# A change to a kernel

A Trainium2 kernel in Tile. Each change is traced through the code before it is run; then its result is given, and at the end why.

## The inputs

From the reference program:

~~~python
D_MODEL = 1024
BATCH = 1
SEQ = 512
DEPTH = 1
MIX_W = D_MODEL
ATT_HEADS = 8
QK_NOPE = 64
QK_ROPE = 32
V_HEAD = 64
ATT_W = ATT_HEADS * V_HEAD
Q_RANK = D_MODEL // 2
KV_RANK = D_MODEL // 4
ROPE_THETA = 10000.0
Q_BLOCK = 128
CONV_CH = MIX_W - ATT_W
CONV_GROUPS = 8
CONV_K = 31
IN_W = Q_RANK + KV_RANK + QK_ROPE + 2 * CONV_CH
PEER_HEADS = 8
PEER_NKEYS = 128
PEER_EXPERTS = PEER_NKEYS * PEER_NKEYS
PEER_TOPK = 16
PEER_DK = 128
PEER_DK_HALF = PEER_DK // 2
PEER_BLOCK = 128
PLE_DIM = 256
EPS = 1e-6
kernel_name = "hymba_mla_conformer_peer_layer"
_drawn_inputs = setup_inputs
def setup_inputs(seed: int = 0) -> dict:
    key = jax.random.key(seed)
    ks = jax.random.split(key, 32)
    f = jnp.float32
    def nrm(k, shape, scale):
        return jax.random.normal(k, shape, f) * scale
    def gain(k, shape):
        return 1.0 + 0.02 * jax.random.normal(k, shape, f)
    L = DEPTH
    x = jax.random.normal(ks[0], (BATCH, SEQ, D_MODEL), f)
    p = jax.random.normal(ks[1], (DEPTH, BATCH, SEQ, PLE_DIM), f)
    offs = jax.random.randint(ks[2], (BATCH, 1), 0, 1024, dtype=jnp.int32)
    positions = offs + jnp.arange(SEQ, dtype=jnp.int32)[None, :]
    return {
        "x": x,
        "p": p,
        "positions": positions,
        "attn_norm": gain(ks[3], (L, D_MODEL)),
        "w_in": nrm(ks[4], (L, D_MODEL, IN_W), D_MODEL ** -0.5),
        "q_norm": gain(ks[5], (L, Q_RANK)),
        "w_uq": nrm(ks[6], (L, Q_RANK, ATT_HEADS * (QK_NOPE + QK_ROPE)), Q_RANK ** -0.5),
        "kv_norm": gain(ks[7], (L, KV_RANK)),
        "w_ukv": nrm(ks[8], (L, KV_RANK, ATT_HEADS * (QK_NOPE + V_HEAD)), KV_RANK ** -0.5),
        "conv_w": nrm(ks[9], (L, CONV_K, CONV_CH), CONV_K ** -0.5),
        "conv_b": nrm(ks[10], (L, CONV_CH), 0.02),
        "conv_ln_g": gain(ks[11], (L, CONV_CH)),
        "conv_ln_b": nrm(ks[12], (L, CONV_CH), 0.02),
        "attn_out_norm": gain(ks[13], (L, ATT_W)),
        "conv_out_norm": gain(ks[14], (L, CONV_CH)),
        "w_out": nrm(ks[15], (L, MIX_W, D_MODEL), MIX_W ** -0.5),
        "ffn_norm": gain(ks[16], (L, D_MODEL)),
        "peer_wq": nrm(ks[17], (L, D_MODEL, PEER_HEADS * PEER_DK), D_MODEL ** -0.5),
        "peer_keys": nrm(ks[18], (L, PEER_HEADS, 2, PEER_NKEYS, PEER_DK_HALF), PEER_DK_HALF ** -0.5),
        "peer_u": nrm(ks[19], (L, PEER_EXPERTS, D_MODEL), D_MODEL ** -0.5),
        "peer_v": nrm(ks[20], (L, PEER_EXPERTS, D_MODEL), (PEER_HEADS ** -0.5)),
        "pl_norm": gain(ks[21], (L, D_MODEL)),
        "pl_gate_w": nrm(ks[22], (L, D_MODEL, D_MODEL), D_MODEL ** -0.5),
        "pl_gate_b": nrm(ks[23], (L, D_MODEL), 0.02),
        "pl_proj": nrm(ks[24], (L, PLE_DIM, D_MODEL), PLE_DIM ** -0.5),
        "final_norm": gain(ks[25], (D_MODEL,)),
    }
def setup_inputs(seed=0):
    import zlib
    import numpy as np
    out = dict(_drawn_inputs(seed))
    spreads = {}
    factors = {'q_norm': 3.568,
     'kv_norm': 2.769,
     'conv_ln_g': 8.748,
     'conv_ln_b': 9.706,
     'attn_out_norm': 11.121,
     'conv_out_norm': 11.647,
     'ffn_norm': 10.704,
     'pl_norm': 64.0,
     'pl_gate_b': 64.0,
     'final_norm': 7.875}
    for name, (base, spread) in spreads.items():
        noise = np.random.default_rng([zlib.crc32(name.encode()), seed]).standard_normal(out[name].shape)
        drawn = base * np.exp(spread * noise) if base else spread * noise
        out[name] = __import__('jax').numpy.asarray(drawn.astype(out[name].dtype))
    for name, factor in factors.items():
        out[name] = (out[name] * factor).astype(out[name].dtype)
    return out
~~~

## The kernel

This version passes the check below. Parts that the changes do not touch are left out, as marked.

~~~python
import math
from contextlib import ExitStack
import concourse.bass as bass
import concourse.tile as tile
from concourse import mybir
from concourse.masks import make_identity
from concourse._compat import with_exitstack
F32 = mybir.dt.float32
F32R = mybir.dt.float32r
BF16 = mybir.dt.bfloat16
F16 = mybir.dt.float16
I32 = mybir.dt.int32
# ... lines 13 to 16 left out
PSUM = bass.MemoryType.PSUM
DRAM = bass.MemoryType.DRAM
P = 128
T = 512
NT = T // P
D = 1024
KD = D // P
QR = 512
KVR = 256
RP = 32
CC = 512
INW = QR + KVR + RP + 2 * CC
NH = 8
DN = 64
DV = 64
DQ = DN + RP
CK = 31
NK = 128
TOPK = 16
NSL = NH * TOPK
PLE = 256
EPS = 1e-6
NCAND = 80
TD = 3 * P
TCH = 16
NTC = TD // TCH
GCH = 8
RING = 17
AHEAD = 2
RBUF = 3
WBUF = 4
EARLY = 66
SPILL = EARLY - 15
GSC = 32768.0
OCH = 8
OG_ACT = 2
GBUF = 4
# ... lines 54 to 61 stand in the diff
         0.10000000149011612, 0.05623413249850273, 0.03162277489900589,
         0.017782794311642647, 0.009999999776482582, 0.005623413249850273,
         0.003162277629598975, 0.0017782794311642647, 0.0010000000474974513,
         0.000562341301701963, 0.0003162277571391314, 0.00017782794020604342]
TWO_PI = [6.28125, 0.00193023681640625, 5.066394805908203e-06, 3.968374517882012e-09]
INV_2PI = 0.15915493667125702
HALF_PI = 1.5707963705062866
MAGIC = 12582912.0
PI_LIM = 3.1415925
PV = {"attn_norm": (0, 8), "q_norm": (8, 4), "kv_norm": (12, 2), "conv_w": (14, 124),
      "conv_b": (138, 4), "mix_norm": (142, 8), "ffn_norm": (150, 8), "pl_norm": (158, 8)}
NPV = 166
@with_exitstack
def hymba_layer(ctx, tc, x, xT, p_t, pos, pvec, conv_ln_g, conv_ln_b, w_in, w_uq, w_ukv, w_out,
                ffn_norm, peer_wq, keys_t, u_tab, u_t, v_tab, gate_w, gate_b, proj_w, final_norm, out):
    nc = tc.nc
    const = ctx.enter_context(tc.tile_pool(name="const", bufs=1))
    stat = ctx.enter_context(tc.tile_pool(name="stat", bufs=4))
    identf = const.tile([P, P], F32, name="identf")
    make_identity(nc, identf)
    identb = const.tile([P, P], BF16, name="identb")
    nc.vector.tensor_copy(identb, identf)
    maskb = const.tile([P, P], BF16, name="maskb")
    nc.gpsimd.memset(maskb, 0.0)
    nc.gpsimd.affine_select(out=maskb, in_=maskb, pattern=[[-1, P]], compare_op=ALU.is_ge,
                            fill=-1e30, base=0, channel_multiplier=1)
    mhalf = const.tile([P, 1], F32, name="mhalf")
    nc.vector.memset(mhalf, -0.5)
    pv = const.tile([P, NPV], F32, name="pv")
    nc.sync.dma_start(pv, pvec)
    pos_i = const.tile([P, NT], I32, name="pos_i")
    nc.sync.dma_start(pos_i, pos)
    def gain(name, k):
        o, n = PV[name]
        return pv[:, o + k:o + k + 1]
    def rsqrt_mean(ss, n, name):
        v = stat.tile([P, 1], F32, name=name + "_v", tag="rs_v")
        nc.vector.tensor_scalar(v, ss, 1.0 / n, EPS, op0=ALU.mult, op1=ALU.add)
        r = stat.tile([P, 1], F32, name=name + "_r", tag=name)
        nc.gpsimd.tensor_tensor(r, v, mhalf, op=ALU.pow)
        return r
    def sumsq(src, width, junk_pool, name):
        ss = stat.tile([P, 1], F32, name=name, tag="ss")
        junk = junk_pool.tile([P, D], BF16, name="junk", tag="junk", bufs=1)
        nc.scalar.activation(junk[:, :width], src, AF.Square, accum_out=ss)
        return ss
    def split_hi(hi, src, g=None):
        if g is None:
            nc.scalar.activation(hi, src, AF.Copy)
        else:
            nc.scalar.activation(hi, src, AF.Copy, scale=g)
    def split_lo(lo, src, hi, g=None):
        nc.vector.scalar_tensor_tensor(lo, src, 1.0 if g is None else g, hi.bitcast(F32),
                                       op0=ALU.mult, op1=ALU.subtract)
    def split(hi, lo, src, g=None):
        split_hi(hi, src, g)
        split_lo(lo, src, hi, g)
    def mm3(ps, lh, ll, rh, rl, first, last):
        nc.tensor.matmul(ps, lh, rh, start=first, stop=False)
        nc.tensor.matmul(ps, lh, rl, start=False, stop=False)
        nc.tensor.matmul(ps, ll, rh, start=False, stop=last)
    mixp = ctx.enter_context(tc.tile_pool(name="mixp", bufs=1))
    wst = ctx.enter_context(tc.tile_pool(name="wst", bufs=RBUF))
    def rows(w, k, c0, c1):
        return w[k * P:(k + 2) * P, c0:c1].rearrange("(i p) n -> p i n", p=P)
    def wpair(srcs, n, gains):
        r = wst.tile([P, 2, 512], F32, name="wr2", tag="wr")
        hi = wst.tile([P, 2, 512], F32R, name="wh2", tag="wh", bufs=WBUF)
        lo = wst.tile([P, 2, 512], F32R, name="wl2", tag="wl", bufs=WBUF)
        o = 0
        for src in srcs:
            w = src.shape[-1]
            nc.sync.dma_start(r[:, :, o:o + w], src)
            o += w
        if gains is None:
            split(hi[:, :, :n], lo[:, :, :n], r[:, :, :n])
        else:
# ... lines 139 to 146 stand in the diff
            return psp.tile([P, 512], F32, name="bank", tag="bank")
        def bank4():
# ... lines 149 to 268 stand in the diff
            else:
                s = tmp.tile([P, NH, RP], F32, name="rsrc", tag="rsrc")
                s = s[:, :heads]
                nc.vector.tensor_scalar(s, src, scale, None, op0=ALU.mult)
            cb = cos_t[:, t:t + 1, :].to_broadcast([P, heads, 16])
            sb = sin_t[:, t:t + 1, :].to_broadcast([P, heads, 16])
            m = tmp.tile([P, NH, 16], F32, name="rm", tag="rm")
            m = m[:, :heads]
            m2 = tmp.tile([P, NH, 16], F32, name="rm2", tag="rm2")
            m2 = m2[:, :heads]
            x1, x2 = s[:, :, 0:16], s[:, :, 16:32]
            nc.vector.tensor_tensor(dst[:, :, 0:16], x1, cb, op=ALU.mult)
            nc.vector.tensor_tensor(m, x2, sb, op=ALU.mult)
            nc.vector.tensor_tensor(dst[:, :, 16:32], x2, cb, op=ALU.mult)
            nc.vector.tensor_tensor(m2, x1, sb, op=ALU.mult)
            nc.vector.tensor_tensor(dst[:, :, 0:16], dst[:, :, 0:16], m, op=ALU.subtract)
            nc.vector.tensor_tensor(dst[:, :, 16:32], dst[:, :, 16:32], m2, op=ALU.add)
        def tr_heads(src, h0, dst, t):
            pt = bank4()
            for j in range(4):
                nc.tensor.transpose(pt[:DQ, j], src[:, j], identf)
            nc.scalar.activation(dst[:DQ, h0:h0 + 4, t * P:(t + 1) * P], pt[:DQ], AF.Copy)
        kT = mid.tile([P, NH, T], F32, name="kT", tag="xh")
        vhl = mid.tile([P, NT, NH, 2, DV], F32R, name="vhl")
# ... lines 293 to 322 stand in the diff
        def tr_split(src, hi, lo, t):
            pt = bank4()
            for c in range(4):
                nc.tensor.transpose(pt[:, c], src[:, c * P:(c + 1) * P], identf)
            split(hi[:, :, t * P:(t + 1) * P], lo[:, :, t * P:(t + 1) * P], pt)
        lng = mid.tile([P, CC], F32, name="lng")
        lnb = mid.tile([P, CC], F32, name="lnb")
        nc.sync.dma_start(lng, conv_ln_g.partition_broadcast(P))
        nc.sync.dma_start(lnb, conv_ln_b.partition_broadcast(P))
        def conv_branch(t):
            ct = bank4()
            for c in range(4):
                nc.tensor.transpose(ct[:, c], cacc[:, c, t * P:(t + 1) * P], identf)
            cf = ct.rearrange("p a b -> p (a b)")
            bs = stat.tile([P, 6], F32, name="bs", tag="bs")
            nc.vector.bn_stats(bs, cf)
            ba = stat.tile([P, 2], F32, name="ba", tag="ba")
# ... lines 340 to 350 stand in the diff
            rc = rsqrt_mean(sumsq(cn, CC, tmp, "ssc"), 4 * CC, "rc")
            yield
            nc.vector.tensor_scalar(cn, cn, rc, 0.5, op0=ALU.mult, op1=ALU.mult)
            yield
            tr_split(cn, mixh[:, 4:8], mixl[:, 4:8], t)
        atts = {}
        def att_scores(t, h):
            nk = (t + 1) * P
            sp = bank()
            nc.tensor.matmul(sp[:, :nk], qT[:DQ, h, t * P:(t + 1) * P], kT[:DQ, h, :nk], start=True, stop=False)
            nc.tensor.matmul(sp[:, t * P:nk], identb, maskb, start=False, stop=True)
            mx = stat.tile([P, 1], F32, name="mx", tag="mx")
            nc.vector.tensor_reduce(mx, sp[:, :nk], axis=AX.X, op=ALU.max)
            nc.vector.tensor_scalar(mx, mx, -scale, None, op0=ALU.mult)
            pr = tmp.tile([P, 512], F32, name="prob", tag="f512", bufs=4)
            sm = stat.tile([P, 1], F32, name="sm", tag="sm")
            nc.scalar.activation(pr[:, :nk], sp[:, :nk], AF.Exp, bias=mx, scale=scale, accum_out=sm)
            rs = stat.tile([P, 1], F32, name="rs", tag="rs", bufs=6)
            nc.vector.reciprocal(rs, sm)
            return pr, rs
        def att_transpose(t, h, pr):
            pt = bank4()
            for j in range(t + 1):
                nc.tensor.transpose(pt[:, j], pr[:, j * P:(j + 1) * P], identf)
            ph = tmp.tile([P, 4, P], F32R, name="ph", tag="ph", bufs=3)
            pl = tmp.tile([P, 4, P], F32R, name="pl", tag="pl", bufs=3)
# ... lines 377 to 384 stand in the diff
                nc.tensor.matmul(av.rearrange("p a d -> p (a d)"), ph[:, j],
                                 vhl[:, j, h].rearrange("p a d -> p (a d)"), start=j == 0, stop=False)
                nc.tensor.matmul(av[:, 0], pl[:, j], vhl[:, j, h, 0], start=False, stop=j == t)
            nc.scalar.activation(att[:, h], av[:, 0], AF.Copy, scale=rs)
            nc.vector.scalar_tensor_tensor(att[:, h], av[:, 1], rs, att[:, h], op0=ALU.mult, op1=ALU.add)
            if h == NH - 1:
# ... lines 391 to 423 stand in the diff
    xnl = mixp.tile([P, KD, T], F32R, name="xnl", tag="mixl")
    dense = ExitStack()
    ps_a = dense.enter_context(tc.tile_pool(name="ps_a", bufs=2, space=PSUM))
    s8 = ExitStack()
    s8p = s8.enter_context(tc.tile_pool(name="s8p", bufs=4, side="right"))
    sc = [s8p.tile([P, 2 * NH, NK], F32, name=f"sc{t}", tag="s8") for t in range(NT)]
    with ExitStack() as fs:
        ps_mm = fs.enter_context(tc.tile_pool(name="ps_mm", bufs=4, space=PSUM))
        ps_tr = fs.enter_context(tc.tile_pool(name="ps_tr", bufs=2, space=PSUM))
        tmp = fs.enter_context(tc.tile_pool(name="tmp", bufs=2))
        mid = fs.enter_context(tc.tile_pool(name="mid", bufs=1))
        h1 = [acc0] + [mid.tile([P, D], F32, name=f"h1_{t}") for t in range(1, NT)]
        for t in range(NT):
            nc.sync.dma_start(h1[t], x[t * P:(t + 1) * P, :])
        for n in range(2):
            cs = slice(n * 512, (n + 1) * 512)
            ps = [ps_mm.tile([P, 512], F32, name="ops", tag="mm") for _ in range(NT)]
            for k2 in range(0, KD, 2):
                hi, lo = wpair([rows(w_out, k2, n * 512, n * 512 + 512)], 512,
                               [gain("mix_norm", k) for k in (k2, k2 + 1)])
                for i in range(2):
                    k = k2 + i
                    for t in range(NT):
                        mm3(ps[t], mixh[:, k, t * P:(t + 1) * P], mixl[:, k, t * P:(t + 1) * P], hi[:, i], lo[:, i],
# ... lines 448 to 471 stand in the diff
            if t:
                nc.sync.dma_start(hd[t], h1[t])
            rf = rsqrt_mean(sumsq(h1[t], D, tmp, "ssf"), D, "rf")
            xt = tmp.tile([P, D], F32, name="xt", tag="xt") if t else xn0
            nc.vector.scalar_tensor_tensor(xt, h1[t], rf, fng, op0=ALU.mult, op1=ALU.mult)
            for g in range(2):
                pt = ps_tr.tile([P, 4, P], F32, name="ttr", tag="tr")
                for c in range(4):
                    nc.tensor.transpose(pt[:, c], xt[:, (g * 4 + c) * P:(g * 4 + c + 1) * P], identf)
                split(xnh[:, g * 4:g * 4 + 4, t * P:(t + 1) * P], xnl[:, g * 4:g * 4 + 4, t * P:(t + 1) * P], pt)
        for g in range(2):
            kraw = mid.tile([P, 4, 2 * NK], F32, name="kraw", tag="kraw")
            nc.vector.memset(kraw, 0.0)
            nc.sync.dma_start(kraw[0:64, :, 0:NK], keys_t[0][:, g * 4:g * 4 + 4])
            nc.sync.dma_start(kraw[64:128, :, NK:], keys_t[1][:, g * 4:g * 4 + 4])
            kbh = mid.tile([P, 4, 2 * NK], F32R, name="kbh", tag="kbh")
            kbl = mid.tile([P, 4, 2 * NK], F32R, name="kbl", tag="kbl")
            split(kbh, kbl, kraw)
            qTh = mid.tile([P, 4, T], F32R, name="pqh", tag="pqh")
            qTl = mid.tile([P, 4, T], F32R, name="pql", tag="pql")
            ps = [ps_mm.tile([P, 512], F32, name="qps", tag="mm") for _ in range(4)]
            for k2 in range(0, KD, 2):
                hi, lo = wpair([rows(peer_wq, k2, g * 512, g * 512 + 512)], 512, None)
                for i in range(2):
                    k = k2 + i
                    for j in range(4):
                        mm3(ps[j], hi[:, i, j * P:(j + 1) * P], lo[:, i, j * P:(j + 1) * P], xnh[:, k], xnl[:, k],
                            k == 0, k == KD - 1)
            for j in range(4):
                split(qTh[:, j], qTl[:, j], ps[j])
            for t in (1, 2, 3, 0):
                for j in range(0, 4, 2):
                    h = g * 4 + j
                    ps = ps_mm.tile([P, 512], F32, name="sps", tag="mm")
                    for i in range(2):
                        mm3(ps[:, i * 256:(i + 1) * 256], qTh[:, j + i, t * P:(t + 1) * P],
                            qTl[:, j + i, t * P:(t + 1) * P], kbh[:, j + i], kbl[:, j + i], True, True)
                    nc.scalar.activation(sc[t][:, 2 * h:2 * h + 4].rearrange("p a n -> p (a n)"), ps, AF.Copy)
    acts = {}
    actp = dense.enter_context(tc.tile_pool(name="actp", bufs=RING))
    ready = {}
    def stage(key, src, shape):
        r = wst.tile(shape, F32, name="tr", tag="wr")
        nc.sync.dma_start(r, src)
        hi = wst.tile(shape, F32R, name="th", tag="wh", bufs=WBUF)
        lo = wst.tile(shape, F32R, name="tl", tag="wl", bufs=WBUF)
# ... lines 518 to 522 left out
    def dense_act(e):
        hi, lo = ready.pop(("A", e))
        ps = ps_a.tile([P, TD], F32, name="aps", tag="a")
# ... lines 526 to 533 left out
    gat = dense.enter_context(tc.tile_pool(name="gat", bufs=GBUF))
    gact = gat.tile([P, NSL], F32, name="gact", bufs=1)
    def gathered():
        for s in range(NSL):
# ... lines 538 to 540 left out
            junk = gat.tile([P, D], BF16, name="gj", tag="gj", bufs=1)
# ... lines 542 to 554 left out
    with ExitStack() as fs:
        ps_g = fs.enter_context(tc.tile_pool(name="ps_g", bufs=4, space=PSUM))
        ps_tr = fs.enter_context(tc.tile_pool(name="ps_tr", bufs=2, space=PSUM))
        tmp = fs.enter_context(tc.tile_pool(name="tmp", bufs=1))
        ohp = fs.enter_context(tc.tile_pool(name="ohp", bufs=2))
        mid = fs.enter_context(tc.tile_pool(name="mid", bufs=1))
# ... lines 561 to 563 left out
        def topk(t):
# ... lines 565 to 640 left out
            pt = ps_tr.tile([P, 4, P], F32, name="str", tag="tr")
# ... lines 642 to 653 left out
            for c in range(P // TCH):
                stg = s8p.tile([P, NK, TCH], F32, name="stg", tag="s8")
                for c0 in range(0, TCH, OCH):
                    cs = slice(c * TCH + c0, c * TCH + c0 + OCH)
# ... lines 658 to 665 left out
                    for q in range(OG_ACT):
                        nc.scalar.activation(og[:, 0, :, q], o2[:, :, q], AF.Copy,
                                             scale=gs[:, cs.start + q:cs.start + q + 1])
# ... lines 669 to 671 left out
                    for q in range(0, OCH, 4):
# ... lines 673 to 676 left out
                        nc.scalar.activation(stg[:, :, c0 + q:c0 + q + 4].rearrange("p n t -> p t n"), gp, AF.Copy,
                                             scale=1.0 / GSC)
# ... lines 679 to 697 left out
        for _ in rt:
            pass
    s8.close()
    with ExitStack() as fs:
# ... lines 702 to 726 left out
        def dense_out(e, first, last):
            hi, lo = ready.pop(("V", e))
            ch, cl = ready.pop(("C", e))
            for b in range(3):
                bs = slice(b * P, (b + 1) * P)
                for n in range(2):
                    cs = slice(n * 512, (n + 1) * 512)
# ... lines 734 to 745 left out
        units = []
# ... lines 747 to 751 left out
        def prep(u):
            kind, i = u
# ... lines 754 to 761 left out
        for j, (kind, i) in enumerate(units):
# ... lines 763 to 770 left out
        for _ in gu:
# ... lines 772 to 779 left out
        def head(t, pool, tag):
# ... lines 781 to 783 left out
            for g in range(2):
                pt = pool.tile([P, 512], F32, name="hst", tag=tag).rearrange("p (a b) -> p a b", a=4)
# ... lines 786 to 791 left out
        def gate_mm(ps, t, k, w):
            hi, lo = w[k // 2]
# ... lines 794 to 803 left out
        for b in range(3):
            for n in range(2):
                cs = slice(n * 512, (n + 1) * 512)
                nc.vector.tensor_tensor(hrow[b + 1][:, cs], vps[b][n], hrow[b + 1][:, cs], op=ALU.add)
        vst.close()
        with ExitStack() as ts:
            ps_t = ts.enter_context(tc.tile_pool(name="ps_t", bufs=6, space=PSUM))
# ... lines 811 to 817 left out
            def finish(t, n, ps):
                cs = slice(n * 512, (n + 1) * 512)
# ... lines 820 to 841 left out
            for t in range(1, NT):
                pl = ps_t.tile([P, 512], F32, name="gpl", tag="t")
# ... lines 844 to 847 left out
def kernel(x, p, positions, attn_norm, w_in, q_norm, w_uq, kv_norm, w_ukv, conv_w, conv_b, conv_ln_g,
# ... lines 849 to 875 left out
    for name, v in ins.items():
        a = A(v)
        arrays["in_" + name] = a
        args.append(nc.dram_tensor("in_" + name, a.shape, mybir.dt.from_np(a.dtype), kind="ExternalInput").ap())
    args.append(nc.dram_tensor("out_y", (T, D), F32, kind="ExternalOutput").ap())
# ... lines 881 to 884 left out
~~~

## The check

Each version is built for the chip and then run in the instruction-level simulator with its race detector on. The run must end, and the outputs must be finite and agree with the reference within bounds. A version can fail by a data race, a semaphore race, a deadlock, NaN or inf, wrong values, a read of memory that it has not written, or a refusal by the build. The simulator fills memory that was never written with NaN and refuses most reads of bytes that still belong to an earlier tile. Tile gives a tile its slot at its first write; tiles of one tag take their slots in the order in which the code first writes them, while other ready work may be reordered; a deadlock over slots is found when the kernel is built.

## Change 1, to the kernel above

~~~diff
--- before.py
+++ after.py
@@ -54,8 +54,12 @@
 G_EARLY = 40
 G_FROM = 20
 N_ROUTE = 231
-CONV_PE = (3,)
-LN_AT = 6
+CONV_PE = (1,)
+TAPS = (9, 7, 7, 0)
+FILL = (2.5, 2.0, 1.5, 1.0)
+LAG_T = 2
+LAG_V = 3
+LN_AT = 24
 W_PAIR = 4.3
 W_SOLO = 1.9
 FREQS = [1.0, 0.5623413324356079, 0.3162277638912201, 0.17782793939113617,
@@ -139,8 +143,11 @@
             for i in range(2):
                 split(hi[:, i, :n], lo[:, i, :n], r[:, i, :n], gains[i])
         return hi, lo
+    dram = ctx.enter_context(tc.tile_pool(name="dram", bufs=1, space=DRAM))
+    ppd = dram.tile([NT, P, D], F32, name="ppd")
     with ExitStack() as fs:
-        psp = fs.enter_context(tc.tile_pool(name="psp", bufs=8, space=PSUM))
+        psp = fs.enter_context(tc.tile_pool(name="psp", bufs=7, space=PSUM))
+        psc = fs.enter_context(tc.tile_pool(name="psc", bufs=1, space=PSUM))
         tmp = fs.enter_context(tc.tile_pool(name="tmp", bufs=2))
         mid = fs.enter_context(tc.tile_pool(name="mid", bufs=1))
         def bank():
@@ -149,120 +156,142 @@
             return bank().rearrange("p (a b) -> p a b", a=4)
         xh = mid.tile([P, KD, T], F32R, name="xh", tag="xh")
         xl = mid.tile([P, KD, T], F32R, name="xl", tag="xl")
+        rx = []
         def load_x(k):
             r = wst.tile([P, 2, 512], F32, name="xraw", tag="wr")
             nc.sync.dma_start(r, rows(xT, k, 0, T))
             for i in range(2):
                 split(xh[:, k + i], xl[:, k + i], r[:, i])
-        rx = []
-        def x_stats():
-            for t in range(NT):
-                xr = tmp.tile([P, D], F32, name="xr", tag="xr", bufs=1)
-                nc.sync.dma_start(xr, x[t * P:(t + 1) * P, :])
-                rx.append(rsqrt_mean(sumsq(xr, D, tmp, f"ssx{t}"), D, f"rx{t}"))
-        def project(w, kn, spans, gname, ah, al, consume, before=None):
+        def x_stats(t):
+            xr = wst.tile([P, D], F32, name="xr", tag="wr")
+            nc.sync.dma_start(xr, x[t * P:(t + 1) * P, :])
+            rx.append(rsqrt_mean(sumsq(xr, D, tmp, f"ssx{t}"), D, f"rx{t}"))
+        waiting = []
+        def flush():
+            while waiting:
+                waiting.pop(0)()
+        def project(w, spans, gname, consume, before=None, after=None):
             n = sum(b - a for a, b in spans)
             ps = [bank() for _ in range(NT)]
-            for k2 in range(0, kn, 2):
+            for k2 in range(0, KD, 2):
                 if before:
                     before(k2)
                 hi, lo = wpair([rows(w, k2, a, b) for a, b in spans], n, [gain(gname, k2), gain(gname, k2 + 1)])
                 for i in range(2):
                     k = k2 + i
                     for t in range(NT):
-                        mm3(ps[t][:, :n], ah[:, k, t * P:(t + 1) * P], al[:, k, t * P:(t + 1) * P],
-                            hi[:, i, :n], lo[:, i, :n], k == 0, k == kn - 1)
-            if before:
-                x_stats()
+                        mm3(ps[t][:, :n], xh[:, k, t * P:(t + 1) * P], xl[:, k, t * P:(t + 1) * P],
+                            hi[:, i, :n], lo[:, i, :n], k == 0, k == KD - 1)
+                flush()
+                if after:
+                    after(k2)
             for t in range(NT):
-                consume(t, ps[t][:, :n])
+                waiting.append(consume(t, ps[t][:, :n]))
+        sin_t = mid.tile([P, NT, 16], F32, name="sin_t")
+        cos_t = mid.tile([P, NT, 16], F32, name="cos_t")
+        def rotary_tables():
+            pos_f = mid.tile([P, NT], F32, name="pos_f")
+            nc.vector.tensor_copy(pos_f, pos_i)
+            ang = mid.tile([P, NT, 16], F32, name="ang")
+            for i in range(16):
+                nc.vector.tensor_scalar(ang[:, :, i], pos_f, FREQS[i], None, op0=ALU.mult)
+            for dst, shift in ((sin_t, 0.0), (cos_t, 0.25)):
+                kt = mid.tile([P, NT, 16], F32, name="kt")
+                nc.vector.tensor_scalar(kt, ang, INV_2PI, shift, op0=ALU.mult, op1=ALU.add)
+                nc.vector.tensor_scalar(kt, kt, MAGIC, None, op0=ALU.add)
+                nc.vector.tensor_scalar(kt, kt, MAGIC, None, op0=ALU.subtract)
+                red = mid.tile([P, NT, 16], F32, name="red")
+                src = ang
+                for c in TWO_PI:
+                    nc.vector.scalar_tensor_tensor(red, kt, -c, src, op0=ALU.mult, op1=ALU.add)
+                    src = red
+                if shift:
+                    nc.vector.tensor_scalar(red, red, HALF_PI, None, op0=ALU.add)
+                nc.vector.tensor_scalar(red, red, PI_LIM, -PI_LIM, op0=ALU.min, op1=ALU.max)
+                nc.scalar.activation(dst, red, AF.Sin)
         yT = mid.tile([P, 4, CK - 1 + T], F32, name="yT")
         nc.vector.memset(yT[:, :, :CK - 1], 0.0)
         def use_glu(half):
             def use(t, ps):
-                y = tmp.tile([P, 256], F32, name="y", tag="y")
+                y = tmp.tile([P, 256], F32, name="y", tag="y", bufs=4)
                 nc.scalar.activation(y, ps[:, 256:], AF.Sigmoid, scale=rx[t])
                 nc.vector.scalar_tensor_tensor(y, ps[:, :256], rx[t], y, op0=ALU.mult, op1=ALU.mult)
-                pt = bank4()
-                for c in range(2):
-                    nc.tensor.transpose(pt[:, c], y[:, c * P:(c + 1) * P], identf)
-                nc.scalar.activation(yT[:, 2 * half:2 * half + 2, CK - 1 + t * P:CK - 1 + (t + 1) * P],
-                                     pt[:, :2], AF.Copy)
+                def turn():
+                    pt = bank4()
+                    for c in range(2):
+                        nc.tensor.transpose(pt[:, c], y[:, c * P:(c + 1) * P], identf)
+                    nc.scalar.activation(yT[:, 2 * half:2 * half + 2, CK - 1 + t * P:CK - 1 + (t + 1) * P],
+                                         pt[:, :2], AF.Copy)
+                return turn
             return use
-        A0 = QR + KVR + RP
-        for half in (1, 0):
-            c0 = half * 256
-            project(w_in, KD, [(A0 + c0, A0 + c0 + 256), (A0 + CC + c0, A0 + CC + c0 + 256)], "attn_norm",
-                    xh, xl, use_glu(half), before=load_x if half else None)
-        sin_t = mid.tile([P, NT, 16], F32, name="sin_t")
-        cos_t = mid.tile([P, NT, 16], F32, name="cos_t")
-        pos_f = mid.tile([P, NT], F32, name="pos_f")
-        nc.vector.tensor_copy(pos_f, pos_i)
-        ang = mid.tile([P, NT, 16], F32, name="ang")
-        for i in range(16):
-            nc.vector.tensor_scalar(ang[:, :, i], pos_f, FREQS[i], None, op0=ALU.mult)
-        for dst, shift in ((sin_t, 0.0), (cos_t, 0.25)):
-            kt = mid.tile([P, NT, 16], F32, name="kt")
-            nc.vector.tensor_scalar(kt, ang, INV_2PI, shift, op0=ALU.mult, op1=ALU.add)
-            nc.vector.tensor_scalar(kt, kt, MAGIC, None, op0=ALU.add)
-            nc.vector.tensor_scalar(kt, kt, MAGIC, None, op0=ALU.subtract)
-            red = mid.tile([P, NT, 16], F32, name="red")
-            src = ang
-            for c in TWO_PI:
-                nc.vector.scalar_tensor_tensor(red, kt, -c, src, op0=ALU.mult, op1=ALU.add)
-                src = red
-            if shift:
-                nc.vector.tensor_scalar(red, red, HALF_PI, None, op0=ALU.add)
-            nc.vector.tensor_scalar(red, red, PI_LIM, -PI_LIM, op0=ALU.min, op1=ALU.max)
-            nc.scalar.activation(dst, red, AF.Sin)
+        cacc = mid.tile([P, 4, T], F32, name="cacc")
+        def tap(c, j):
+            o = PV["conv_w"][0] + c * CK + j
+            return pv[:, o:o + 1]
+        def conv_dve():
+            for pair in ((2, 3), (0, 1)):
+                for j in range(CK):
+                    for c in pair:
+                        if c in CONV_PE:
+                            continue
+                        if j == 0:
+                            nc.vector.tensor_scalar(cacc[:, c], yT[:, c, 0:T], tap(c, 0), gain("conv_b", c),
+                                                    op0=ALU.mult, op1=ALU.add)
+                        else:
+                            nc.vector.scalar_tensor_tensor(cacc[:, c], yT[:, c, j:j + T], tap(c, j), cacc[:, c],
+                                                           op0=ALU.mult, op1=ALU.add)
+                        yield
+        def conv_pe():
+            for c in CONV_PE:
+                yh = mid.tile([P, CK - 1 + T], F32R, name="yh", tag="yh")
+                yl = mid.tile([P, CK - 1 + T], F32R, name="yl", tag="yl")
+                split(yh, yl, yT[:, c])
+                ps = psc.tile([P, T], F32, name="cps", tag="cps")
+                for j in range(CK):
+                    dh = tmp.tile([P, P], F32R, name="dh", tag="dh", bufs=3)
+                    dl = tmp.tile([P, P], F32R, name="dl", tag="dl", bufs=3)
+                    split(dh, dl, identf, tap(c, j))
+                    mm3(ps, dh, dl, yh[:, j:j + T], yl[:, j:j + T], j == 0, j == CK - 1)
+                    yield 0.64
+                nc.scalar.activation(cacc[:, c], ps, AF.Identity, bias=gain("conv_b", c))
+        conv = conv_dve()
+        def taps(n):
+            for _ in range(n):
+                next(conv, None)
         kpe = mid.tile([P, NT, RP], F32, name="kpe")
         rq, rkv = {}, {}
         lath = mixp.tile([P, KD, T], F32R, name="lath", tag="mixh")
         latl = mixp.tile([P, KD, T], F32R, name="latl", tag="mixl")
         def use_kv(t, ps):
-            kvf = tmp.tile([P, KVR], F32, name="kvf", tag="y")
+            kvf = tmp.tile([P, KVR], F32, name="kvf", tag="y", bufs=4)
             nc.scalar.activation(kvf, ps[:, :KVR], AF.Copy, scale=rx[t])
             nc.vector.tensor_scalar(kpe[:, t], ps[:, KVR:], rx[t], None, op0=ALU.mult)
-            rkv[t] = rsqrt_mean(sumsq(kvf, KVR, tmp, "sskv"), KVR, f"rkv{t}")
-            pt = bank4()
-            for c in range(2):
-                nc.tensor.transpose(pt[:, c], kvf[:, c * P:(c + 1) * P], identf)
-            split(lath[:, 4:6, t * P:(t + 1) * P], latl[:, 4:6, t * P:(t + 1) * P], pt[:, :2])
+            def turn():
+                rkv[t] = rsqrt_mean(sumsq(kvf, KVR, tmp, "sskv"), KVR, f"rkv{t}")
+                pt = bank4()
+                for c in range(2):
+                    nc.tensor.transpose(pt[:, c], kvf[:, c * P:(c + 1) * P], identf)
+                split(lath[:, 4:6, t * P:(t + 1) * P], latl[:, 4:6, t * P:(t + 1) * P], pt[:, :2])
+            return turn
         def use_q(t, ps):
             qf = tmp.tile([P, QR], F32, name="qf", tag="f512", bufs=4)
             nc.scalar.activation(qf, ps, AF.Copy, scale=rx[t])
-            rq[t] = rsqrt_mean(sumsq(qf, QR, tmp, "ssq"), QR, f"rq{t}")
-            pt = bank4()
-            for c in range(4):
-                nc.tensor.transpose(pt[:, c], qf[:, c * P:(c + 1) * P], identf)
-            split(lath[:, 0:4, t * P:(t + 1) * P], latl[:, 0:4, t * P:(t + 1) * P], pt)
-        project(w_in, KD, [(QR, QR + KVR + RP)], "attn_norm", xh, xl, use_kv)
-        project(w_in, KD, [(0, QR)], "attn_norm", xh, xl, use_q)
-        cacc = mid.tile([P, 4, T], F32, name="cacc")
-        def tap(c, j):
-            o = PV["conv_w"][0] + c * CK + j
-            return pv[:, o:o + 1]
-        for c in CONV_PE:
-            yh = mid.tile([P, CK - 1 + T], F32R, name="yh", tag="yh")
-            yl = mid.tile([P, CK - 1 + T], F32R, name="yl", tag="yl")
-            split(yh, yl, yT[:, c])
-            ps = bank()
-            for j in range(CK):
-                dh = tmp.tile([P, P], F32R, name="dh", tag="dh", bufs=3)
-                dl = tmp.tile([P, P], F32R, name="dl", tag="dl", bufs=3)
-                split(dh, dl, identf, tap(c, j))
-                mm3(ps, dh, dl, yh[:, j:j + T], yl[:, j:j + T], j == 0, j == CK - 1)
-            nc.scalar.activation(cacc[:, c], ps, AF.Identity, bias=gain("conv_b", c))
-        for j in range(CK):
-            for c in range(4):
-                if c in CONV_PE:
-                    continue
-                if j == 0:
-                    nc.vector.tensor_scalar(cacc[:, c], yT[:, c, 0:T], tap(c, 0), gain("conv_b", c),
-                                            op0=ALU.mult, op1=ALU.add)
-                else:
-                    nc.vector.scalar_tensor_tensor(cacc[:, c], yT[:, c, j:j + T], tap(c, j), cacc[:, c],
-                                                   op0=ALU.mult, op1=ALU.add)
+            def turn():
+                rq[t] = rsqrt_mean(sumsq(qf, QR, tmp, "ssq"), QR, f"rq{t}")
+                pt = bank4()
+                for c in range(4):
+                    nc.tensor.transpose(pt[:, c], qf[:, c * P:(c + 1) * P], identf)
+                split(lath[:, 0:4, t * P:(t + 1) * P], latl[:, 0:4, t * P:(t + 1) * P], pt)
+            return turn
+        A0 = QR + KVR + RP
+        def glu_spans(half):
+            c0 = A0 + half * 256
+            return [(c0, c0 + 256), (c0 + CC, c0 + CC + 256)]
+        project(w_in, glu_spans(1), "attn_norm", use_glu(1), before=load_x, after=lambda k: x_stats(k // 2))
+        rotary_tables()
+        project(w_in, glu_spans(0), "attn_norm", use_glu(0), after=lambda k: taps(TAPS[0]))
+        project(w_in, [(QR, QR + KVR + RP)], "attn_norm", use_kv, after=lambda k: taps(TAPS[1]))
+        project(w_in, [(0, QR)], "attn_norm", use_q, after=lambda k: taps(TAPS[2]))
         def rotate(dst, src, scale, t, heads):
             if scale is None:
                 s = src
@@ -293,30 +322,41 @@
         kro = mid.tile([P, NT, RP], F32, name="kro")
         for t in range(NT):
             rotate(kro[:, t:t + 1], kpe[:, t:t + 1], None, t, 1)
-        def use_ukv(c):
-            def use(t, ps):
-                kf = tmp.tile([P, 4, DQ], F32, name="kf", tag="kf")
-                nc.vector.tensor_copy(kf[:, :, DN:], kro[:, t:t + 1].to_broadcast([P, 4, RP]))
-                pr = ps.rearrange("p (h d) -> p h d", h=4)
-                nc.scalar.activation(kf[:, :, :DN], pr[:, :, :DN], AF.Copy, scale=rkv[t])
-                vh = vhl[:, t, c * 4:c * 4 + 4, 0]
-                nc.scalar.activation(vh, pr[:, :, DN:], AF.Copy, scale=rkv[t])
-                nc.vector.scalar_tensor_tensor(vhl[:, t, c * 4:c * 4 + 4, 1], pr[:, :, DN:], rkv[t],
-                                               vh.bitcast(F32), op0=ALU.mult, op1=ALU.subtract)
-                tr_heads(kf, c * 4, kT, t)
-            return use
         qT = mid.tile([P, NH, T], F32, name="qT", tag="xl")
-        def use_uq(c):
-            def use(t, ps):
-                qs = tmp.tile([P, 4, DQ], F32, name="qs", tag="kf")
-                pr = ps.rearrange("p (h d) -> p h d", h=4)
-                nc.scalar.activation(qs[:, :, :DN], pr[:, :, :DN], AF.Copy, scale=rq[t])
-                rotate(qs[:, :, DN:], pr[:, :, DN:], rq[t], t, 4)
-                tr_heads(qs, c * 4, qT, t)
-            return use
-        for c in range(2):
-            project(w_ukv, 2, [(c * 512, c * 512 + 512)], "kv_norm", lath[:, 4:6], latl[:, 4:6], use_ukv(c))
-            project(w_uq, 4, [(c * 384, c * 384 + 384)], "q_norm", lath, latl, use_uq(c))
+        def use_ukv(c, t, ps):
+            kf = tmp.tile([P, 4, DQ], F32, name="kf", tag="kf")
+            nc.vector.tensor_copy(kf[:, :, DN:], kro[:, t:t + 1].to_broadcast([P, 4, RP]))
+            pr = ps.rearrange("p (h d) -> p h d", h=4)
+            nc.scalar.activation(kf[:, :, :DN], pr[:, :, :DN], AF.Copy, scale=rkv[t])
+            vh = vhl[:, t, c * 4:c * 4 + 4, 0]
+            nc.scalar.activation(vh, pr[:, :, DN:], AF.Copy, scale=rkv[t])
+            nc.vector.scalar_tensor_tensor(vhl[:, t, c * 4:c * 4 + 4, 1], pr[:, :, DN:], rkv[t],
+                                           vh.bitcast(F32), op0=ALU.mult, op1=ALU.subtract)
+            return lambda: tr_heads(kf, c * 4, kT, t)
+        def use_uq(c, t, ps):
+            qs = tmp.tile([P, 4, DQ], F32, name="qs", tag="kf")
+            pr = ps.rearrange("p (h d) -> p h d", h=4)
+            nc.scalar.activation(qs[:, :, :DN], pr[:, :, :DN], AF.Copy, scale=rq[t])
+            rotate(qs[:, :, DN:], pr[:, :, DN:], rq[t], t, 4)
+            return lambda: tr_heads(qs, c * 4, qT, t)
+        made = set()
+        def units(c):
+            for kind, w, kn, n, gname, ko, use in (("kv", w_ukv, 2, 512, "kv_norm", 4, use_ukv),
+                                                   ("q", w_uq, 4, 384, "q_norm", 0, use_uq)):
+                ws = [wpair([rows(w, k, c * n, c * n + n)], n, [gain(gname, k), gain(gname, k + 1)])
+                      for k in range(0, kn, 2)]
+                for t in range(NT):
+                    ps = bank()[:, :n]
+                    for k in range(kn):
+                        hi, lo = ws[k // 2]
+                        mm3(ps, lath[:, ko + k, t * P:(t + 1) * P], latl[:, ko + k, t * P:(t + 1) * P],
+                            hi[:, k % 2, :n], lo[:, k % 2, :n], k == 0, k == kn - 1)
+                    turn = use(c, t, ps)
+                    flush()
+                    waiting.extend((turn, lambda key=(kind, c, t): made.add(key)))
+                    if t == NT - 1 and kind == "q":
+                        flush()
+                    yield kn * n * 3 / 2400
         mixh = mixp.tile([P, KD, T], F32R, name="mixh", tag="mixh")
         mixl = mixp.tile([P, KD, T], F32R, name="mixl", tag="mixl")
         scale = DQ ** -0.5
@@ -340,11 +380,11 @@
             nc.vector.bn_aggr(ba, bs)
             rl = rsqrt_mean(ba[:, 1:2], 1, "rl")
             yield
-            cn = tmp.tile([P, CC], F32, name="cn", tag="cn")
+            cn = tmp.tile([P, CC], F32, name="cn", tag="cn", bufs=3)
             nc.vector.tensor_scalar(cn, cf, ba[:, 0:1], rl, op0=ALU.subtract, op1=ALU.mult)
             nc.vector.tensor_tensor(cn, cn, lng, op=ALU.mult)
             nc.vector.tensor_tensor(cn, cn, lnb, op=ALU.add)
-            th = tmp.tile([P, CC], F32, name="th", tag="th", bufs=1)
+            th = tmp.tile([P, CC], F32, name="th", tag="junk", bufs=1)
             nc.scalar.activation(th, cn, AF.Tanh, scale=0.5)
             yield
             nc.vector.scalar_tensor_tensor(cn, th, 1.0, cn, op0=ALU.add, op1=ALU.mult)
@@ -377,8 +417,8 @@
             split(ph[:, :t + 1], pl[:, :t + 1], pt[:, :t + 1])
             return ph, pl
         def att_values(t, h, ph, pl, rs):
-            if h == 0:
-                atts[t] = tmp.tile([P, NH, DV], F32, name="att", tag="att")
+            if t not in atts:
+                atts[t] = tmp.tile([P, NH, DV], F32, name="att", tag="att", bufs=4)
             att = atts[t]
             av = bank()[:, :2 * DV].rearrange("p (a d) -> p a d", a=2)
             for j in range(t + 1):
@@ -391,33 +431,66 @@
                 af = att.rearrange("p h d -> p (h d)")
                 ra = rsqrt_mean(sumsq(af, CC, tmp, "ssa"), CC, "ra")
                 nc.vector.tensor_scalar(af, af, ra, None, op0=ALU.mult)
-        items = [(t, h) for t in range(NT) for h in range(NH)]
+        def embedding():
+            pth, ptl = wpair([rows(p_t, 0, 0, T)], T, None)
+            for n in range(2):
+                hi, lo = wpair([rows(proj_w, 0, n * 512, n * 512 + 512)], 512, None)
+                for t in range(NT):
+                    ps = bank()
+                    for k in range(2):
+                        mm3(ps, pth[:, k, t * P:(t + 1) * P], ptl[:, k, t * P:(t + 1) * P], hi[:, k], lo[:, k],
+                            k == 0, k == 1)
+                    po = tmp.tile([P, 512], F32, name="po", tag="cn", bufs=3)
+                    nc.scalar.activation(po, ps, AF.Copy)
+                    nc.sync.dma_start(ppd[t, :, n * 512:n * 512 + 512], po)
+                    yield 1.28
+        def filler():
+            yield from units(0)
+            yield from units(1)
+            yield from conv_pe()
+            yield from embedding()
+        fill = filler()
+        items = [(t, h) for c in range(2) for t in range(NT) for h in range(c * 4, c * 4 + 4)]
         n_it = len(items)
         soft, tran = {}, {}
-        branch = [g for g in map(conv_branch, range(NT))]
+        branch = [conv_branch(t) for t in range(NT)]
+        credit = 0.0
         for s in range(n_it + 7):
             if s < n_it:
-                soft[s] = att_scores(*items[s])
-            if 0 <= s - 2 < n_it:
-                tran[s - 2] = att_transpose(*items[s - 2], soft[s - 2][0])
-            if 0 <= s - 3 < n_it:
-                i = s - 3
+                t, h = items[s]
+                while ("q", h // 4, t) not in made:
+                    next(fill)
+                soft[s] = att_scores(t, h)
+            if 0 <= s - LAG_T < n_it:
+                tran[s - LAG_T] = att_transpose(*items[s - LAG_T], soft[s - LAG_T][0])
+            credit += FILL[items[s][0]] if s < n_it else 0.0
+            while credit > 0:
+                w = next(fill, None)
+                if w is None:
+                    break
+                credit -= w
+            taps(TAPS[3])
+            if 0 <= s - LAG_V < n_it:
+                i = s - LAG_V
                 att_values(*items[i], *tran.pop(i), soft.pop(i)[1])
+            if s == LN_AT:
+                for _ in fill:
+                    pass
+                for _ in conv:
+                    pass
             if s >= LN_AT:
                 i = (s - LN_AT) // 5
                 if i < NT:
                     next(branch[i], None)
-            if 0 <= s - 6 < n_it and items[s - 6][1] == NH - 1:
-                t = items[s - 6][0]
+            if 0 <= s - LAG_V - 3 < n_it and items[s - LAG_V - 3][1] == NH - 1:
+                t = items[s - LAG_V - 3][0]
                 tr_split(atts.pop(t).rearrange("p h d -> p (h d)"), mixh[:, 0:4], mixl[:, 0:4], t)
     hpool = ctx.enter_context(tc.tile_pool(name="hpool", bufs=1))
-    dram = ctx.enter_context(tc.tile_pool(name="dram", bufs=1, space=DRAM))
     acc0 = hpool.tile([P, D], F32, name="acc0")
     xn0 = hpool.tile([P, D], F32, name="xn0")
     hd = dram.tile([NT, P, D], F32, name="hd")
     gd = dram.tile([NTC, P, NK, TCH], F32, name="gd")
     ad = dram.tile([SPILL, P, TD], F32, name="ad")
-    ppd = dram.tile([NT, P, D], F32, name="ppd")
     pidx = hpool.tile([P, NSL], I32, name="pidx")
     pg0 = hpool.tile([P, NSL], F32, name="pg0")
     xnh = mixp.tile([P, KD, T], F32R, name="xnh", tag="mixh")
@@ -448,24 +521,6 @@
                             k == 0, k == KD - 1)
             for t in range(NT):
                 nc.vector.tensor_tensor(h1[t][:, cs], ps[t], h1[t][:, cs], op=ALU.add)
-        ph = mid.tile([P, 2, T], F32R, name="pTh", tag="pqh")
-        pl = mid.tile([P, 2, T], F32R, name="pTl", tag="pql")
-        pr = mid.tile([P, 2, T], F32, name="pTr", tag="kraw")
-        for k in range(2):
-            nc.sync.dma_start(pr[:, k], p_t[k * P:(k + 1) * P, :])
-        split(ph, pl, pr)
-        for n in range(2):
-            cs = slice(n * 512, (n + 1) * 512)
-            ps = [ps_mm.tile([P, 512], F32, name="pps", tag="mm") for _ in range(NT)]
-            hi, lo = wpair([rows(proj_w, 0, n * 512, n * 512 + 512)], 512, None)
-            for k in range(2):
-                for t in range(NT):
-                    mm3(ps[t], ph[:, k, t * P:(t + 1) * P], pl[:, k, t * P:(t + 1) * P], hi[:, k], lo[:, k],
-                        k == 0, k == 1)
-            for t in range(NT):
-                po = tmp.tile([P, 512], F32, name="po", tag="po")
-                nc.scalar.activation(po, ps[t], AF.Copy)
-                nc.sync.dma_start(ppd[t, :, cs], po)
         fng = mid.tile([P, D], F32, name="fng")
         nc.sync.dma_start(fng, ffn_norm.partition_broadcast(P))
         for t in range(NT):
~~~

### Trace

1. The diff, hunk by hunk.
 - Constants: `CONV_PE` goes from (3,) to (1,). `TAPS`, `FILL`, `LAG_T` and `LAG_V` are new. `LN_AT` goes from 6 to 24.
 - Pools: DRAM `ppd` moves to the front; `psp` drops from 8 to 7 banks; `psc` takes one.
 - Projection: `x_stats` takes slots of tag `wr`; `consume` now returns closures, held in `waiting` and run by `flush`. Tag `y` gets 4 slots. The rotary tables become a function, the convolution two generators.
 - Up-projections become `units(c)`, pulled by the attention loop. kT, qT, vhl and tag `kf` are touched.
 - `conv_branch`: tag `cn` gets 3 slots, `th` moves to tag `junk`.
 - Attention: `att` gets 4 slots, items run with the head half outermost, and `embedding` moves in as filler (replacing the removed later block).

2. PSUM. `psp` 7 plus `psc` 1 is 8 banks, and `cps` is [P, 512] F32, 2048 bytes, one bank. A projection holds four banks. The next one writes four more, and its fourth waits only on the first old bank, whose `consume` precedes it in the code. Turn banks come in `flush` after the first pair, when all old readers have been issued. No cycle.

3. Deferred closures. Do the turns run before their results are read? Glu(1) turns run in glu(0) after k2=0, ahead of `after(k2)`, so yT chunks 2 and 3 exist before the first tap. Glu(0) turns run in the kv projection. The kv turns run in the q projection, so `rkv` and lath 4:6 exist for `units(0)`. The q turns run at the first kv unit's `flush()`, before any q unit reads `rq` or lath 0:4. `rx` is filled at k = 0, 2, 4, 6, before any consume. Closed.

4. Taps. `conv_dve` yields 3 × 31 = 93 times. Glu(0) takes 4 × 9 = 36, all from chunks 2 and 3 (62 in all). The kv projection takes 28, total 64, so taps 63 and 64 touch chunk 0, after the glu(0) turns. The q projection brings 92. The last one is drained at s == 24, as is chunk 1 from `conv_pe`. cacc is complete before any `conv_branch`.

5. `made`. At s=0, `while ("q", h // 4, t) not in made: next(fill)` pulls four kv units, then q units until the flush in q t=1 adds ("q",0,0). All kT and vhl of that half are issued earlier. The last q unit flushes itself, so ("q",c,3) is added and `next(fill)` does not run out. `kf` has two slots and two live tiles. `ws` holds at most two pairs in four slots; `embedding` holds two. Closed.

6. Rings. Scores are transposed two items later, so 3 `prob` tiles are live in 4 slots. `rs` has 4 live in 6. `att` has four tiles in four slots, created once per t and popped after h = 7. Items t=0..3, h=7 sit at 19, 23, 27 and 31; their `tr_split` comes at s = 25, 29, 33 and 37, all inside the loop. kT reuses xh, and mixh reuses lath's slot, only after their readers in code order.

7. `th` in tag `junk`. Both are 2048 bytes. At s=25 branch 0 writes `th`; at s=26 `att_values` for item 23 calls `sumsq`, which writes `junk`, before the step that reads `th`. Can that be a cycle? The read of `th` needs only `th` and `cn`, not that junk. It may go ahead of the waiting junk write, so the slot is released. No deadlock shown.

8. SBUF in this scope, bytes per partition. mixp is 32768, wst 12288 + 32768. mid is xh, xl 32768; five small tables 1280; pos_f about 32; yT 8672; cacc 8192; kpe and kro 1024; yh, yl 4336; vhl 16384; lng, lnb 4096: about 76784. tmp is junk 2048, y 4096, f512 8192, dh/dl 3072, rsrc and rm 4096, kf 3072, ph/pl 12288, cn 6144, att 8192: 51200. const is about 1760, and stat about 3.3 KB if slots are padded to 32 bytes. The total is near 210,800. The Trainium skill's SBUF page gives about 208 KiB usable, 212,992, so it fits by about 2 KB, with the stat padding the uncertain part.

9. `LN_AT` by hand. The loop is `for s in range(n_it + 7)`. n_it = 2 × 4 × 4 = 32, so s runs 0 to 38. A step is `i = (s - LN_AT) // 5` with one `next(branch[i], None)` per s. The generator has four yields: after `rl`, after the tanh, after `rc`, and before `tr_split`. It therefore needs five calls, and the fifth runs `tr_split(cn, mixh[:, 4:8], mixl[:, 4:8], t)`.
 - Branch 0: s = 24..28. Branch 1: s = 29..33.
 - Branch 2: s = 34..38, with its `tr_split` at s = 38, the last trip.
 - Branch 3 would need s = 39..43. Those trips do not exist.
 With the old `LN_AT` of 6 the four ran over s = 6..25.

10. Is branch 3 drained elsewhere? The `s == LN_AT` block drains `fill` and `conv`, not `branch`. After the loop, the next printed line is `hpool = ctx.enter_context(...)`, contiguous in the hunk. Nothing advances `branch[3]`. Hence mixh[:, 4:8, 384:512] and the same part of mixl have no writer; the other `tr_split` covers only 0:4.

11. Who reads those bytes? The output projection loops k over 0..7 and all four t: `mm3(ps[t], mixh[:, k, t * P:(t + 1) * P], mixl[...], ...)`. At k=4, t=3 it reads the unwritten part. mixh occupies the slot of `lath` (tag `mixh`, one buffer): lath wrote chunks 4 and 5 there, and chunks 6 and 7 were written by neither. So chunk 4 still belongs to the earlier tile, and the simulator refuses that read.

12. Remaining: `ppd` is written in `embedding`, drained by s == 24, with `po` staged through SBUF before the DMA. p_t rows 0..255 fit `rows(p_t, 0, 0, T)`. `after` and `before` index x correctly. Engine operands are legal: ScalarE and VectorE read PSUM, with SBUF outputs.

13. Weighing. The missing fourth branch holds on every schedule and needs no timing. Build-stage risks, SBUF room and the shared `junk` slot, seem to close. The first failure to expect is the refused read of mixh chunk 4, rows of t=3, in the output projection, before any NaN reaches an output.

Verdict before the run: it reads memory that it has not written, or goes out of bounds (chance of passing: 3 in 100).

### Result

The version read memory that it had not written, or went out of bounds.

~~~text
RuntimeError: Attempt to read data for sbuf tensor mixh_1000 (id: 143) accessed memory that's potentially conflicting with
  - lath_108 (line 263, id: 19)
~~~

## Trying a fix

Steps 9 to 11 found this. The conflicting bytes, mixh_1000 over lath_108 (id 19, line 263), fit the chunk 4 columns of t=3 that `branch[3]` never writes. Draining every branch after the loop supplies mixh and mixl and keeps `LN_AT` at 24.

~~~diff
--- before.py
+++ after.py
@@ -486,4 +486,7 @@
                 t = items[s - LAG_V - 3][0]
                 tr_split(atts.pop(t).rearrange("p h d -> p (h d)"), mixh[:, 0:4], mixl[:, 0:4], t)
+        for g in branch:
+            for _ in g:
+                pass
     hpool = ctx.enter_context(tc.tile_pool(name="hpool", bufs=1))
     acc0 = hpool.tile([P, D], F32, name="acc0")
~~~

Branches 0 to 2 end at s = 28, 33 and 38, so only `branch[3]` still has work; its `tr_split` fills chunks 4 to 7 of both tiles for t=3. No pool grows, and the new `th`, `cn` and bank tiles follow the loop's last uses in code order. The build already accepted the shared `junk` slot. What remains is a value error or race hidden behind the refused read; the deferred turns and taps recount as complete. Chance of passing: 88 in 100.

The patched version passed the check.

The pass confirms that `branch[3]` was all the refused read lacked: the drain supplies `mixh` and `mixl` chunks 4 to 7 for t=3. The patched version was not run on a chip. The patch cures the fault. It gives up placing the last branch's five calls between attention items in code order. By the count, `LN_AT = 19` would also leave twenty trips, but no run tested that.

## Why change 1 failed

The simulator's rule decides the case: most reads of bytes that still belong to an earlier tile are refused, this matmul's among them. `mixh` takes the one slot of its tag after `lath`, so each byte of it that is read needs its own write first. Before the change, `LN_AT = 6` left 33 trips for the twenty calls, which ended at s = 25.

By the code, a chip would project stale latents and unwritten bytes for the last 128 tokens (not run).

The trace in hindsight. In step 4 one detail is false: by the `FILL` credits `conv_pe` finishes chunk 1 by s = 19 and not in the drain at s == 24. Its conclusion that cacc is complete before any `conv_branch` holds. Steps 9 and 10 decided it: 15 trips from s = 24 against the 20 calls that four branches need, and no drain elsewhere. The result also settles two open doubts for the build: the SBUF sum of step 8 and the shared `junk` slot of step 7, since the kernel was built and reached a read of `mixh`. The patched version keeps that shared slot and passed.

To carry over. When a start constant delays generators stepped inside a loop of fixed length, multiply the generators by the calls each needs and compare with the trips left. Check too whether anything drains them after the loop before their output is read.
